# A change to a kernel

A Trainium2 kernel in raw Bass. Each change is traced through the code before it is run; then its result is given, and at the end why.

## The inputs

From the reference program:

~~~python
D_MODEL = 2048
BATCH = 1
SEQ = 256
DEPTH = 1
MIX_WIDTH = D_MODEL
ATTN_WIDTH = MIX_WIDTH // 2
LRU_WIDTH = MIX_WIDTH - ATTN_WIDTH
HEAD_DIM = 64
N_Q_HEADS = ATTN_WIDTH // HEAD_DIM
N_KV_HEADS = 4
Q_PER_KV = N_Q_HEADS // N_KV_HEADS
WINDOW = 128
BLOCK = 128
ROPE_THETA = 10000.0
LRU_BLOCK = 64
N_LRU_BLOCKS = LRU_WIDTH // LRU_BLOCK
CONV_WIDTH = 4
CONV_PAD_LEFT = 2
CONV_PAD_RIGHT = CONV_WIDTH - 1 - CONV_PAD_LEFT
LRU_C = 8.0
PEER_HEADS = 8
PEER_QDIM = 256
PEER_HALF = PEER_QDIM // 2
N_KEYS = 128
N_EXPERTS = N_KEYS * N_KEYS
PEER_TOPK = 16
PEER_CHUNK = 128
EPS = 1e-6
NEG = -1e30
Q_COLS = N_Q_HEADS * HEAD_DIM
KV_COLS = N_KV_HEADS * HEAD_DIM
IN_COLS = Q_COLS + 2 * KV_COLS + 2 * LRU_WIDTH
DEPTH_2 = 2
N_A_LAYERS = DEPTH_2 // 2
N_B_LAYERS = DEPTH_2 - N_A_LAYERS
SSD_EXPAND = 2
SSD_D_INNER = SSD_EXPAND * D_MODEL
SSD_HEAD_DIM = 64
SSD_N_HEADS = SSD_D_INNER // SSD_HEAD_DIM
SSD_N_GROUPS = 8
SSD_HEADS_PER_GROUP = SSD_N_HEADS // SSD_N_GROUPS
def setup_inputs(seed=0):
    out = dict(first_inputs(seed))
    for name, value in second_inputs(seed + 1).items():
        if name != "x":
            out[name + "_2"] = value
    return out
def setup_inputs(seed=0):
    import zlib
    import numpy as np
    out = dict(_drawn_inputs(seed))
    spreads = {}
    factors = {'sink': 8.0,
     'fwd_ba': 8.0,
     'fwd_bx': 8.0,
     'bwd_ba': 8.0,
     'bwd_bx': 8.0,
     'g_attn_out': 4.927,
     'g_lru_out': 5.356,
     'g_ffn': 8.0,
     'ada_b_2': 6.647,
     'ln_g_2': 3.938,
     'ln_b_2': 4.016,
     'a_conv_b_2': 8.0,
     'a_D_2': 8.0,
     'a_norm_g_2': 8.0}
    for name, (base, spread) in spreads.items():
        noise = np.random.default_rng([zlib.crc32(name.encode()), seed]).standard_normal(out[name].shape)
        drawn = base * np.exp(spread * noise) if base else spread * noise
        out[name] = __import__('jax').numpy.asarray(drawn.astype(out[name].dtype))
    for name, factor in factors.items():
        out[name] = (out[name] * factor).astype(out[name].dtype)
    return out
~~~

## The kernel

This version passes the check below. Parts that the changes do not touch are left out, as marked.

~~~python
from contextlib import ExitStack
import numpy as np
import concourse.bass as bass
from concourse import mybir
ALU = mybir.AluOpType
ACT = mybir.ActivationFunctionType
AX = mybir.AxisListType
F32 = mybir.dt.float32
F32R = mybir.dt.float32r
BF16 = mybir.dt.bfloat16
U32 = mybir.dt.uint32
ds = bass.ds
P = 128
S = 256
TT = S // P
D = 2048
KC = D // P
TILE = 1024
# ... lines 19 to 24 left out
LRU = 1024
LC = LRU // P
# ... lines 27 to 32 left out
DI = 4096
SG, SN, SHEADS = 8, 128, 64
XC = DI // P
BC = XC + 2 * SG
# ... lines 37 to 46 left out
PC = Columns()
# ... lines 48 to 55 left out
CC = Columns()
# ... lines 57 to 70 left out
FIRST_BODY = {}
BODIES = 0
for _name, _n in STREAM:
    FIRST_BODY[_name] = BODIES
# ... lines 75 to 90 left out
        self.eng, self.sem, self.n = eng, sem, 0
# ... lines 92 to 98 left out
    def wait(self, back=0):
# ... lines 100 to 111 left out
def build(nc, a, out):
    ctx = ExitStack()
    with ctx:
# ... lines 115 to 119 left out
        def sem(name):
            if name not in names:
                names[name] = ctx.enter_context(nc.semaphore(name))
            return names[name]
        PS = psum("PS", [P, 8, 512])
# ... lines 125 to 136 left out
        xt_hi = sb("xt_hi", [P, KC, S], F32R)
        xt_lo = sb("xt_lo", [P, KC, S], F32R)
        raw = sb("raw", [P, 4, TILE])
        w_hi = sb("w_hi", [P, 4, TILE], F32R)
        w_lo = sb("w_lo", [P, 4, TILE], F32R)
# ... lines 142 to 146 left out
        pc = sb("pc", [P, PC.n])
# ... lines 148 to 155 left out
        ones = cc[:, CC["ones"]:CC["ones"] + P]
        mixer = ExitStack()
        rr = sb("rr", [P, 2, LC, S], F32, mixer)
        convT = sb("convT", [P, LC, S], F32, mixer)
        gateT = sb("gateT", [P, LC, S], F32, mixer)
# ... lines 161 to 171 left out
        y_hi = sb("y_hi", [P, KC, S], F32R, mixer)
        y_lo = sb("y_lo", [P, KC, S], F32R, mixer)
# ... lines 174 to 185 left out
        rstdb = xtmp
# ... lines 187 to 234 left out
        xbc = sb("xbc", [P, BC, S], F32, ssd)
# ... lines 236 to 250 left out
        zt = sb("zt", [P, 2, S], F32, ssd)
# ... lines 252 to 282 left out
        last = ExitStack()
# ... lines 284 to 294 left out
        hi_done, lo_done, tile_used = sem("hi_done"), sem("lo_done"), sem("tile_used")
# ... lines 296 to 298 left out
        xt_turned, xt_hi_done, xt_lo_done = sem("xt_turned"), sem("xt_hi_done"), sem("xt_lo_done")
        act_free, dve_free = sem("act_free"), sem("dve_free")
        ACT_BLOCKS = {"gate": 0, "w_pq": 8, "up0": 24, "up1": 56, "up2": 88, "up3": 120, "z": 152, "k2": 184, "q2": 208}
# ... lines 302 to 307 stand in the diff
        block = ctx.enter_context(nc.Block())
        def one(tensor, i):
            return tensor[:, ds(i, 1), :].rearrange("p a s -> p (a s)")
# ... lines 311 to 337 left out
        def _(sp):
            sp.dma_start(X[:, 0, :], a["x"][:, 0, :]).then_inc(x_loaded[0], 16)
            sp.dma_start(pc[:, :], a["pc"]).then_inc(params_loaded, 16)
            sp.dma_start(X[:, 1, :], a["x"][:, 1, :]).then_inc(x_loaded[1], 16)
            sp.dma_start(cc[:, :], a["cc"]).then_inc(consts_loaded, 16)
            def weight(name, j, u, half=0):
                first = name == STREAM[0][0] and type(j) is int
                if not first:
                    sp.wait_ge(lo_done, 4 * (j + FIRST_BODY[name]) + u - 3)
# ... lines 347 to 379 left out
        def _(pool):
            pool.memset(wbd[:, :, :, :], 0.0).then_inc(sem("bd_zero"), 1)
            pool.wait_ge(sem("bd_zero"), 1)
            pool.wait_ge(lo_done, 4)
# ... lines 384 to 391 left out
            def low(body, u):
                pool.wait_ge(hi_done, 4 * body + u + 1)
                pool.tensor_tensor(w_lo[:, u, :], raw[:, u, :], w_hi[:, u, :].bitcast(F32), ALU.subtract)\
                    .then_inc(lo_done, 1)
            def lows(name, start=0, end=None):
                if start == 0:
                    pool.wait_ge(lo_done, 4 * (FIRST_BODY[name] + 1))
# ... lines 399 to 458 left out
        def _(pe):
            def three(o, w_h, w_l, x_h, x_l, start, stop):
                pe.matmul(o, w_h, x_h, start=start, stop=False, skip_group_check=True)
                pe.matmul(o, w_h, x_l, start=False, stop=False, skip_group_check=True)
                return pe.matmul(o, w_l, x_h, start=False, stop=stop, skip_group_check=True)
            def block_product(name, j, b, o, source=(xt_hi, xt_lo)):
                for h in range(2):
                    u = 2 * b + h
                    pe.wait_ge(lo_done, 4 * j + (4 * FIRST_BODY[name] + u + 1))
                    for k in range(8):
                        w = slice(k * P, k * P + P)
                        last = three(o, w_hi[:, u, w], w_lo[:, u, w],
                                     source[0][:, 8 * h + k, :], source[1][:, 8 * h + k, :],
                                     h == 0 and k == 0, h == 1 and k == 7)
                    last.then_inc(tile_used, 1)
# ... lines 474 to 478 left out
            def turned_blocks(name, free, before, n, between=()):
                for h in range(2):
                    pe.wait_ge(lo_done, 4 * FIRST_BODY[name] + h + 1)
# ... lines 482 to 487 left out
                    last.then_inc(tile_used, 1)
# ... lines 489 to 509 left out
            def token_columns(tiles, body0, bank0, kpt, after=None, source=(xt_hi, xt_lo)):
                n = 16 // kpt
                for i in range(n):
                    pe.wait_ge(lo_done, tiles + (body0 * 4 + i + 1))
# ... lines 514 to 525 left out
                    last.then_inc(tile_used, 1)
# ... lines 527 to 549 left out
            def gate_unit(n):
# ... lines 551 to 554 left out
                for c in range(2):
                    last = pe.matmul(PS[:, 6 + n % 2, c * S:c * S + S], wbd[:, kind, 2 * pair + c, :],
                                     convT[:, 2 * pair + c, :], start=True, stop=True)
                last.then_inc(sem("unit_done"), 1)
            def gate_units(tile):
                if tile < 8:
                    gate_unit(2 * tile)
                    gate_unit(2 * tile + 1)
# ... lines 563 to 574 stand in the diff
                pe.wait_ge(sem("rope_done"), 1)
                for tt in range(TT):
                    for c in range(QC // P):
# ... lines 578 to 583 left out
            def scores(n):
                tt, g = steps[n]
                if n:
                    pe.wait_ge(sem("scores_read"), n)
                else:
                    pe.wait_ge(sem("qkT_done"), 2)
                for i in range(2):
                    for par in range(2):
                        h = slice(64 * par, 64 * par + 64)
                        last = pe.matmul(PS[:, par, i * S:i * S + S],
                                         qT[h, 2 * g + i, tt * P:tt * P + P], kT[h, g, :], start=True, stop=True)
                last.then_inc(sem("scores_done"), 1)
            def turn_probs(n):
                pe.wait_ge(sem("probs_done"), n + 1)
                if n:
                    pe.wait_ge(sem("pT_done"), n)
                for i in range(4):
                    for kc in range(2):
                        last = pe.transpose(PS[:, 4 + i // 2, ((i % 2) * 2 + kc) * P:((i % 2) * 2 + kc + 1) * P],
                                            pr[:, i, kc * P:kc * P + P], ident)
                last.then_inc(sem("p_turned"), 1)
            def values(n):
                tt, g = steps[n]
                pe.wait_ge(sem("pT_done"), n + 1)
                if n:
                    pe.wait_ge(sem("attn_out"), n)
                for i in range(4):
                    for kc in range(2):
                        last = pe.matmul(PS[:, 6, i * HD:i * HD + HD], pT[:, 2 * i + kc, :],
# ... lines 613 to 668 stand in the diff
            out_tile(31, (1,)).then_inc(tile_used, 1)
            pe.wait_ge(sem("x1_done"), 1)
            pe.wait_ge(sem("diag_done"), 3)
            turn(1, lambda tt: diag[:, tt, :])
            turned_blocks("w_pq", act_free, ACT_BLOCKS["w_pq"], 1)
            pe.wait_ge(sem("keys_loaded"), 16)
            pe.wait_ge(act_free, 2 + ACT_BLOCKS["w_pq"] + 16)
# ... lines 676 to 681 left out
            def up_body(name, j):
                for b in range(2):
                    pe.wait_ge(act_free, 2 * j + (ACT_BLOCKS[name] + b + 1))
# ... lines 685 to 713 left out
            def up_stage(quarter, n_before):
# ... lines 715 to 717 left out
                def spread_body(j, added=0):
                    for b in range(2):
# ... lines 720 to 722 left out
                        pe.wait_ge(act_free, 2 * j + (ACT_BLOCKS[up] + b + 1))
# ... lines 724 to 733 left out
            def down_tile(name, j, u, half, start=False, stop=False, last_block=None, rows=(1, 0)):
                pe.wait_ge(lo_done, 4 * (j + FIRST_BODY[name]) + u + 1)
                pe.wait_ge(stage_lo_done, 4 * j + (CHUNKS[name] + u + 1))
                for tt in rows:
                    if tt == 0 and last_block:
                        pe.wait_ge(act_free, last_block)
# ... lines 740 to 749 left out
            def down_stage(quarter, n_before, spreading, sums):
# ... lines 751 to 754 left out
                def body(j, half, **at_end):
                    for u in range(4):
# ... lines 757 to 759 left out
                        down_tile(down, j, u, half).then_inc(tile_used, 1)
                def first_body(half):
                    for u in range(4):
# ... lines 763 to 769 left out
                        down_tile(down, 8 * half, u, half, start=u == 0, last_block=last_block).then_inc(tile_used, 1)
# ... lines 771 to 781 left out
                for u in range(4):
                    if spreading and u < 2:
                        spread_parts(14 + u, n_before, u, 4 + 2 * u)
                    down_tile(down, 7, u, 0, stop=u == 3).then_inc(tile_used, 1)
# ... lines 786 to 797 left out
                for u in range(4 if quarter < 3 else 2):
                    down_tile(down, 15, u, 1, stop=u == 3).then_inc(tile_used, 1)
                if quarter == 3:
                    down_tile(down, 15, 2, 1, rows=(0,))
                    down_tile(down, 15, 3, 1, stop=True, rows=(0,)).then_inc(sem("first_rows"), 1)
                    down_tile(down, 15, 2, 1, rows=(1,)).then_inc(tile_used, 1)
                    down_tile(down, 15, 3, 1, stop=True, rows=(1,)).then_inc(tile_used, 1)
# ... lines 805 to 846 left out
            def first_group():
                pe.wait_ge(sem("conv_read"), 2 + XC + SG + 1)
# ... lines 849 to 867 left out
            for n in range(SHEADS):
                g, k = divmod(n, 8)
                h, b = n % 2, n // 2
                if h == 0 and b >= 2:
                    pe.wait_ge(sem("z_taken"), b - 1)
                pe.wait_ge(lo_done, 4 * FIRST_BODY["z"] + n + 1)
                for kk in range(8):
                    w = slice(kk * P, kk * P + P)
                    last = three(PS[:, z_bank[b % 2], 0:S], w_hi[:, n % 4, w], w_lo[:, n % 4, w],
                                 xt_hi[:, 8 * h + kk, :], xt_lo[:, 8 * h + kk, :],
                                 h == 0 and kk == 0, h == 1 and kk == 7)
                last.then_inc(tile_used, 1)
                if h:
                    y_pair(b)
                if n == 0:
                    pe.wait_ge(sem("ssd_ready"), 1)
                    pe.wait_ge(dve_free, 2 + DVE_BLOCKS["xbc"] + BC)
                if k == 0 and g + 1 < SG:
# ... lines 886 to 892 stand in the diff
                if i < XC:
                    pieces = [(i, g * 512, 2 * tt + g, tt) for tt in range(TT) for g in range(2)]
                else:
                    part, pair = divmod(i - XC, XC // 2)
                    pieces = [(2 * pair + k, k * 512, 4 + 2 * part + tt, tt) for k in range(2) for tt in rows]
                pe.wait_ge(stage_lo_done, CHUNKS["a_out"] + pieces[-1][0] + 1)
                for chunk, c, bank, tt in pieces:
                    y_h, y_l = (st_hi, st_lo) if chunk < 2 else (a_hi, a_lo)
                    t, o = slice(tt * P, tt * P + P), PS[:, bank, :]
                    pe.matmul(o, y_h[:, chunk, t], w_hi[:, i % 4, c:c + 512], start=chunk == 0, stop=False,
                              skip_group_check=True)
                    pe.matmul(o, y_l[:, chunk, t], w_hi[:, i % 4, c:c + 512], start=False, stop=False,
# ... lines 905 to 913 left out
            pe.wait_ge(sem("cb_done"), SG)
            pe.wait_ge(sem("xd_done"), 2 * SG)
            pe.wait_ge(sem("sums_out"), SG - 1)
            for i in range(4 * NB["a_out"] - 2):
                if i == XC:
                    pe.wait_ge(sem("z_taken"), XC)
                    pe.wait_ge(sem("sums_out"), SG)
                if i == XC + XC // 2:
                    pe.wait_ge(sem("y_added"), XC)
                    pe.wait_ge(sem("gates_out"), 1)
                norm_tile(i).then_inc(tile_used, 1)
                if i == 1:
                    pe.wait_ge(sem("y_added"), XC - 1)
                    group_sum(SG - 1, 5)
                    pe.wait_ge(sem("z_taken"), XC - 1)
# ... lines 929 to 933 left out
            norm_tile(62, (1,)).then_inc(tile_used, 1)
            norm_tile(63, (1,)).then_inc(tile_used, 1)
# ... lines 936 to 938 left out
            pe.wait_ge(act_free, 2 + ACT_BLOCKS["k2"] + 24)
# ... lines 940 to 964 left out
            def head_scores(h):
                pe.wait_ge(act_free, 2 + ACT_BLOCKS["q2"] + 3 * h + 3)
# ... lines 967 to 1014 left out
            def out_tile(i):
                part, pair = OUT_TILES[i]
                pe.wait_ge(lo_done, 4 * FIRST_BODY["b_out"] + i + 1)
                pe.wait_ge(sem("o_low"), 2 * pair + 2)
                for k in range(2):
                    chunk = 2 * pair + k
                    for tt in range(TT):
                        o, t, c = PS[:, 2 * part + tt, :], slice(tt * P, tt * P + P), slice(k * 512, k * 512 + 512)
                        pe.matmul(o, o_hi[:, chunk, t], w_hi[:, i % 4, c], start=chunk == 0, stop=False,
                                  skip_group_check=True)
                        pe.matmul(o, o_lo[:, chunk, t], w_hi[:, i % 4, c], start=False, stop=False,
                                  skip_group_check=True)
                        last = pe.matmul(o, o_hi[:, chunk, t], w_lo[:, i % 4, c], start=False, stop=chunk == DH - 1,
                                         skip_group_check=True)
                last.then_inc(tile_used, 1)
# ... lines 1030 to 1041 left out
        def _(act):
            def high(body, u, first=False):
                act.wait_ge(raw_loaded[u], 16 * (body + 1))
                if not first:
                    act.wait_ge(tile_used, 4 * body + u - 3)
                act.activation(w_hi[:, u, :], raw[:, u, :], ACT.Copy).then_inc(hi_done, 1)
            def bodies(name, evac=None, start=0, n=None, last=False):
                n = NB[name] if n is None else n
                with act.Fori(start, start + n) as j:
                    for u in range(4):
                        if not last:
                            high(j + FIRST_BODY[name] + 1, u)
                        if evac and u % 2 == 1:
                            act.wait_ge(tile_used, 4 * (j + FIRST_BODY[name]) + u + 1)
# ... lines 1056 to 1075 left out
            def root(o, i, scale, eps):
                return act.activation(o, i, ACT.Sqrt, scale=scale, bias=pc[:, PC[eps]:PC[eps] + 1])
            def first_root():
                act.activation(stat[:, 10:11], stat[:, 11:12], ACT.Sqrt)
            act.sem_inc(act_free, 2)
# ... lines 1081 to 1088 left out
            root(stat[:, 2:4], stat[:, 0:2], 1.0 / D, "eps").then_inc(sem("rms_root"), 1)
# ... lines 1090 to 1109 left out
            def decays(step):
# ... lines 1111 to 1113 left out
                if step % (2 * LC) < LC:
                    act.activation(aa[:, dr, c, :], rr[:, dr, c, :], ACT.Exp,
                                   scale=spl[:, 7, dr * LC + c:dr * LC + c + 1]).then_inc(sem("decay_taken"), 1)
                else:
                    if c == 0:
                        act.wait_ge(sem("decay_taken"), LC * (dr + 1))
                    last = act.activation(rr[:, dr, c, :], rr[:, dr, c, :], ACT.Tanh,
                                          scale=spl[:, 6, dr * LC + c:dr * LC + c + 1])
# ... lines 1122 to 1132 left out
            act.wait_ge(tile_used, 4 * f + 12)
            act.wait_ge(sem("unit_done"), 16)
            for tt in range(TT):
                act.activation(qn[:, tt, :], PS[:, 2 + 2 * tt:4 + 2 * tt, :].rearrange("p b n -> p (b n)"), ACT.Copy)\
                    .then_inc(sem("q_out"), 1)
            f = FIRST_BODY["kv"] + 1
            for i in range(8):
                high(f + i // 4, i % 4)
                if i in (3, 6):
                    dr = i // 6
                    act.wait_ge(sem("one_minus_done"), dr + 1)
                    act.activation(rr[:, dr, :, :], rr[:, dr, :, :], ACT.Sqrt,
# ... lines 1145 to 1155 stand in the diff
                if n:
                    act.wait_ge(sem("p_turned"), n)
                act.activation(sm[:, n, 1, :], sm[:, n, 1, :], ACT.Exp).then_inc(sem("sink_exp"), 1)
                for i in range(4):
                    last = act.activation(pr[:, i, :], sc[:, i, :], ACT.Exp, bias=sm[:, n, 0, i:i + 1],
                                          accum_out=sm[:, n, 2, i:i + 1])
                last.then_inc(sem("probs_done"), 1)
            def turned_probs(n):
                act.wait_ge(sem("p_turned"), n + 1)
                if n:
                    act.wait_ge(sem("pv_done"), n)
                act.activation(pT[:, :, :].rearrange("p c s -> p (c s)"), PS[:, 4:6, :].rearrange("p b n -> p (b n)"),
                               ACT.Copy).then_inc(sem("pT_done"), 1)
            def row_squares(tt):
                act.wait_ge(sem("attn_out"), 4 * tt + 4)
# ... lines 1171 to 1211 stand in the diff
                act.activation(PS[:, 2 * tt:2 * tt + 2, :].rearrange("p b n -> p (b n)"),
                               X[:, tt, half * TILE:half * TILE + TILE], ACT.Square,
# ... lines 1214 to 1224 stand in the diff
            high(f + 7, 2)
            half_squares(1, 1)
            act.wait_ge(sem("sums_added"), 1)
            root(stat[:, 2:4], stat[:, 0:2], 1.0 / D, "eps").then_inc(sem("rms_root"), 1)
            high(f + 7, 3)
            turned(1, lambda c: pc[:, PC["g_ffn"] + c:PC["g_ffn"] + c + 1])
            bodies("w_pq", lambda i, b: act.activation(
                one(pqT, i), PS[:, b, 0:S], ACT.Copy).then_inc(act_free, 1))
# ... lines 1233 to 1237 left out
            act.activation(silu_c[:, :], pc[:, PC["cond"]:PC["cond"] + KC], ACT.Silu).then_inc(sem("silu_c_done"), 1)
            first_gelu = lambda i, b: act.activation(
                one(hid0, i), PS[:, b, 0:S], ACT.Gelu_apprx_tanh).then_inc(act_free, 1)
# ... lines 1241 to 1245 left out
            act.activation(slot_gate[:, 0, :], PS[:, 4, 0:S], ACT.Copy).then_inc(sem("slot_gate_high"), 1)
            act.activation(iota2[:, :, :], cc[:, CC["iota"]:CC["iota"] + NK].unsqueeze(2).to_broadcast([P, NK, 2]),
                           ACT.Copy)
            act.activation(slotsT[:, :, :], PS[:, 2:4, 0:S], ACT.Copy).then_inc(sem("route_over"), 1)
# ... lines 1250 to 1253 left out
            def up_stage(quarter):
                f = FIRST_BODY[f"up{quarter}"]
                def gelu(i, b, body):
                    act.wait_ge(tile_used, 4 * body + 2 * b + 2)
                    act.activation(one(hid[quarter % 2], i), PS[:, b, 0:S], ACT.Gelu_apprx_tanh).then_inc(act_free, 1)
# ... lines 1259 to 1274 left out
            def down_stage(quarter, more=False):
                f = FIRST_BODY[f"down{quarter}"]
                def body(j, first_chunk):
# ... lines 1278 to 1307 left out
            root(stat[:, 2:4], stat[:, 0:2], 1.0 / D, "eps").then_inc(sem("rms_root"), 1)
# ... lines 1309 to 1313 left out
            def silu(i, b):
                act.wait_ge(sem("conv_done"), i + 1)
                act.activation(one(xbc, i), cbuf[:, b, :], ACT.Silu,
                               bias=pc[:, ds(i + PC["a_conv_b"], 1)]).then_inc(sem("conv_read"), 1)
# ... lines 1318 to 1323 left out
            act.activation(w_dt_hi[:, :, :], w_dt[:, :, :], ACT.Copy).then_inc(sem("w_dt_high"), 1)
# ... lines 1325 to 1412 left out
            for t in range(48):
# ... lines 1414 to 1416 left out
                if 27 <= t < 27 + KC:
# ... lines 1418 to 1421 left out
                    act.activation(xt2_hi[:, c, :], PS[:, 4 + c % 4, 0:S], ACT.Identity,
                                   scale=mod[:, 64 + c:65 + c], bias=mod[:, 48 + c:49 + c]).then_inc(xt_hi_done, 1)
# ... lines 1424 to 1475 left out
        def _(dve):
            link = Chain(dve, dve_link)
            def low(body, u):
                dve.wait_ge(hi_done, 4 * body + u + 1)
                dve.tensor_tensor(w_lo[:, u, :], raw[:, u, :], w_hi[:, u, :].bitcast(F32), ALU.subtract)\
                    .then_inc(lo_done, 1)
# ... lines 1482 to 1532 left out
            def row_norms(n):
                dve.wait_ge(sem("rms_root"), n)
                link(dve.reciprocal(stat[:, 12:14], stat[:, 2:4]))
                for tt in range(TT):
                    last = dve.tensor_scalar(diag[:, tt, :], ident, stat[:, 12 + tt:13 + tt], None, ALU.mult)
                last.then_inc(sem("diag_done"), 1)
# ... lines 1539 to 1603 left out
            def drive(dr):
                x = ii[:, dr, :, :]
                dve.wait_ge(sem("root_done"), dr + 1)
                link(dve.scalar_tensor_tensor(wide(x), wide(x), 0.5, wide(rr[:, dr, :, :]), ALU.mult, ALU.mult))
            def scan(dr):
                a0, u0, o0 = wide(aa[:, dr, :, :]), wide(ii[:, dr, :, :]), wide(rr[:, dr, :, :])
                if dr:
                    a0, u0, o0 = a0[:, ::-1], u0[:, ::-1], o0[:, ::-1]
                link(dve.tensor_tensor_scan(o0, a0, u0, 0.0, ALU.mult, ALU.add))
# ... lines 1613 to 1634 left out
            def maxima(n):
                tt, g = steps[n]
                dve.wait_ge(sem("scores_done"), n + 1)
                if n:
                    dve.wait_ge(sem("probs_done"), n)
                window = cw[:, CW["window"] + tt * S:CW["window"] + (tt + 1) * S].unsqueeze(1).to_broadcast([P, 4, S])
                dve.scalar_tensor_tensor(sc[:, :, :], banks(0, 2).rearrange("p (h s) -> p h s", s=S),
                                         HD ** -0.5, window, ALU.mult, ALU.add).then_inc(sem("scores_read"), 1)
                dve.wait_ge(sem("scores_read"), n + 1)
                link(dve.tensor_reduce(sm[:, n, 0, :], sc[:, :, :], AX.X, ALU.max))
                link(dve.tensor_tensor(sm[:, n, 0, :], sm[:, n, 0, :], sinkb[:, 4 * g:4 * g + 4], ALU.max))
                link(dve.tensor_tensor(sm[:, n, 1, :], sinkb[:, 4 * g:4 * g + 4], sm[:, n, 0, :], ALU.subtract))
                dve.tensor_scalar(sm[:, n, 0, :], sm[:, n, 0, :], -1.0, None, ALU.mult).then_inc(sem("max_done"), 1)
            def head_rows(n):
                tt, g = steps[n]
                dve.wait_ge(sem("probs_done"), n + 1)
                link(dve.tensor_tensor(sm[:, n, 1, :], sm[:, n, 1, :], sm[:, n, 2, :], ALU.add))
                link(dve.reciprocal(sm[:, n, 1, :], sm[:, n, 1, :]))
                dve.wait_ge(sem("pv_done"), n + 1)
                o = yn[:, tt, g * S:(g + 1) * S].rearrange("p (i r d) -> p r i d", i=2, r=2)
                dve.tensor_tensor(o, PS[:, 6, 0:S].rearrange("p (r i d) -> p r i d", r=2, i=2),
                                  sm[:, n, 1, :].rearrange("p (r i) -> p r i", r=2).unsqueeze(3)
# ... lines 1657 to 1695 stand in the diff
            f = FIRST_BODY["w_out"] + 1
# ... lines 1697 to 1708 stand in the diff
                    add_columns(t - 17, 0)
            dve.wait_ge(sem("first_rows"), 1)
            add_columns(0, 1)
            dve.wait_ge(tile_used, 4 * FIRST_BODY["w_out"] + 32)
            add_columns(1, 1)
            low(f + 7, 2)
# ... lines 1715 to 1718 left out
            row_norms(3)
# ... lines 1720 to 1817 left out
            def up_stage(quarter, n_before, next_spread=None):
# ... lines 1819 to 1821 left out
                def body(j):
# ... lines 1823 to 1868 left out
            def down_stage(quarter, n_before=0, spreading=False, sums=False, products=True, next_spread=None, more=False):
# ... lines 1870 to 1872 left out
                def body(j, first_chunk, half):
# ... lines 1874 to 1917 left out
                dve.wait_ge(tile_used, 4 * FIRST_BODY["xbc"])
# ... lines 1919 to 1924 left out
            dve.wait_ge(act_free, 2 + ACT_BLOCKS["up0"] + EB)
            dve.wait_ge(lo_done, 4 * (FIRST_BODY["up1"] + 1))
# ... lines 1927 to 1931 left out
            dve.wait_ge(act_free, 2 + ACT_BLOCKS["up3"] + EB)
# ... lines 1933 to 1953 left out
            def convolved_body(j):
                for b in range(2):
                    i = 2 * j + b
                    dve.wait_ge(tile_used, 4 * j + (4 * FIRST_BODY["xbc"] + 2 * b + 2))
# ... lines 1958 to 2007 left out
            with dve.Fori(22, NB["xbc"]) as j:
# ... lines 2009 to 2013 left out
            def mixed(n):
                g = n // 8
                dve.wait_ge(sem("decays_taken"), n + 1)
# ... lines 2017 to 2033 stand in the diff
                link(dve.tensor_tensor(sq[:, 0:2, :], sq[:, 0:2, :], sq[:, 2:4, :], ALU.add))
                dve.tensor_tensor(sq[:, 0, :], sq[:, 0, :], sq[:, 1, :], ALU.add).then_inc(sem("chunks_summed"), 1)
            def inverted_sum(g, bank=2):
                dve.wait_ge(sem("group_summed"), g + 1)
                o = rg[:, S * g:S * g + S]
                dve.tensor_scalar(o, PS[:, bank, 0:S], 1.0 / 512, LN_EPS, ALU.mult, ALU.add).then_inc(sem("sums_out"), 1)
                dve.wait_ge(sem("sums_out"), g + 1)
                dve.reciprocal(o, o).then_inc(sem("root_inverted"), 1)
            def norm_chunk(c):
# ... lines 2043 to 2045 left out
                dve.scalar_tensor_tensor(xbc[:, c, :], xbc[:, c, :], pc[:, PC["norm_g"] + c:PC["norm_g"] + c + 1],
                                         rg[:, S * g:S * g + S], ALU.mult, ALU.mult).then_inc(sem("ssd_normed"), 1)
            def chunk_low(c):
                dve.wait_ge(stage_hi_done, CHUNKS["a_out"] + c + 1)
                dve.wait_ge(sem("ssd_normed"), c + 1)
                if c < 2:
                    o, y_h = st_lo[:, c, :], st_hi[:, c, :]
                else:
                    o, y_h = a_lo[:, c, :], a_hi[:, c, :]
                dve.tensor_tensor(o, xbc[:, c, :], y_h.bitcast(F32), ALU.subtract).then_inc(stage_lo_done, 1)
            mixed(0)
# ... lines 2057 to 2064 stand in the diff
                if n % 2 == 0 and n:
                    add(n // 2 - 1)
                if k == 2 and g + 1 < SG:
                    scaled_group(g + 1)
                if k == 4 and g:
# ... lines 2070 to 2083 stand in the diff
                mod_add(84, 12, 0, 7).then_inc(sem("mod_done"), 1)
                dve.wait_ge(sem("mod_done"), 8)
                link.post(dve.tensor_scalar(mod[:, 32:48], mod[:, 32:48], 1.0, None, ALU.add))
# ... lines 2087 to 2090 left out
            def part_product(part, tt):
# ... lines 2092 to 2095 left out
                else:
                    dve.wait_ge(tile_used, 4 * f + (32, 48, 64)[part])
# ... lines 2098 to 2254 left out
            def add_part(part):
                c = slice(part * 512, part * 512 + 512)
                dve.wait_ge(tile_used, 4 * f + (7, 8, 12, 16)[part])
# ... lines 2258 to 2306 left out
def lay_out(i):
    f = np.float32
    c = np.ascontiguousarray
    def columns(v):
        return v.reshape(-1, P).T
    def blocks(w):
        n = w.shape[1] // P
        return c(w.reshape(2, 8, P, n, P).transpose(3, 0, 2, 1, 4)).reshape(2 * n, P, TILE)
# ... lines 2315 to 2317 left out
    o = {}
    o["x"] = c(i["x"].reshape(TT, P, D).transpose(1, 0, 2))
    o["q"] = c(w_in[:, :q_end]).reshape(KC, P, TILE)
# ... lines 2321 to 2328 stand in the diff
    v = i["v_emb"][0].reshape(NK, NK, 2, TILE)
    o["v_emb"] = c(v.transpose(1, 2, 0, 3)).reshape(2 * NK, P, TILE)
    o["xbc"] = blocks(a_in[:, DI:DI + BC * P])
    o["z"] = blocks(a_in[:, :DI])
    o["w_dt"] = c(a_in[:, DI + BC * P:].reshape(KC, P, SHEADS).transpose(1, 0, 2))
    w = i["a_out_w_2"][0].reshape(XC, P, D)
    narrow = w[:, :, TILE:].reshape(XC // 2, 2, P, 2, 512).transpose(3, 0, 2, 1, 4).reshape(XC, P, TILE)
    o["a_out"] = c(np.concatenate([w[:, :, :TILE], narrow]))
# ... lines 2337 to 2354 left out
    pc = np.zeros((P, PC.n), f)
# ... lines 2356 to 2419 left out
~~~

## The check

Each version is built for the chip and then run in the instruction-level simulator with its race detector on. The run must end, and the outputs must be finite and agree with the reference within bounds. A version can fail by a data race, a semaphore race, a deadlock, NaN or inf, wrong values, a read of memory that it has not written, or a refusal by the build. The simulator fills memory that was never written with NaN and refuses most reads of bytes that still belong to an earlier tile. The race detector takes semaphore waits and drains, with what follows from them, as order. Queue order serves between TensorE's matmuls and transposes, except in the row-tile case below; on another engine it does not order a compute instruction's write after an earlier compute instruction's read, whatever the distance. It also counts as data races, when nothing orders them, two engines on one PSUM bank and 32-partition quadrant, reads included; two matmuls from different row tiles of one tiling mode into one bank and quadrant; and two Pool instructions in which different Q7 cores both read or both write the same 16 partitions, the cores being counted from each operand's start partition. A wait on an engine's compute instruction covers its earlier compute instructions. Most reads of SBUF or PSUM bytes last written under another tensor's name are refused, padding included.

## Change 1, to the kernel above

~~~diff
--- before.py
+++ after.py
@@ -302,6 +302,9 @@
         DVE_BLOCKS = {"rec": 0, "xbc": 8}
         CHUNKS = {"down0": 0, "down1": 64, "down2": 128, "down3": 192, "a_out": 256}
         z_bank = (7, 4)
+        SCORES_AT = (3, 4, 6, 7, 8, 10, 11, 12)
+        TURN_AT = tuple(s + 2 for s in SCORES_AT)
+        VALUES_AT = tuple(s + 3 for s in SCORES_AT)
         PIECE_AT = {0: 0, 1: 1, 4: 2, 8: 3}
         GATE_UNITS = [(kind, pair) for kind in (0, 2, 1, 3) for pair in range(LC // 2)]
         dve_link = sem("dve_link")
@@ -563,12 +566,18 @@
             token_columns(0, FIRST_BODY["q"], 2, 1, after=gate_units)
             token_columns(0, FIRST_BODY["kv"], 0, 2)
             steps = [(tt, g) for tt in range(TT) for g in range(NKV)]
-            def gate_block(b):
-                if b < 2:
+            def gate_half(s):
+                b, h = divmod(s, 2)
+                if h == 0 and b < 2:
                     pe.wait_ge(sem("q_out"), 2)
-                else:
+                elif h == 0:
                     pe.wait_ge(act_free, ACT_BLOCKS["gate"] + b + 1)
-                block_product("gate", b // 2, b % 2, PS[:, 2 + b % 2, 0:S])
+                pe.wait_ge(lo_done, 4 * FIRST_BODY["gate"] + s + 1)
+                for k in range(8):
+                    w = slice(k * P, k * P + P)
+                    last = three(PS[:, 2 + b % 2, 0:S], w_hi[:, s % 4, w], w_lo[:, s % 4, w],
+                                 xt_hi[:, 8 * h + k, :], xt_lo[:, 8 * h + k, :], h == 0 and k == 0, h == 1 and k == 7)
+                last.then_inc(tile_used, 1)
             def turn_heads():
                 pe.wait_ge(sem("q_out"), 2)
                 pe.wait_ge(sem("unit_read"), 16)
@@ -613,56 +622,52 @@
                                          kvn[:, kc, NKV * HD + g * HD:NKV * HD + g * HD + HD],
                                          start=kc == 0, stop=kc == 1, skip_group_check=True)
                 last.then_inc(sem("pv_done"), 1)
-            for b in range(8):
-                gate_block(b)
-                if b == 0:
+            for s in range(16):
+                gate_half(s)
+                if s == 2:
                     turn_heads()
-                if b >= 3:
-                    values(b - 3)
-                if b >= 2:
-                    turn_probs(b - 2)
-                if b >= 1:
-                    scores(b - 1)
-            values(5)
-            turn_probs(6)
-            scores(7)
-            values(6)
-            turn_probs(7)
-            pe.wait_ge(sem("lru_squared"), 1)
-            for c in range(LC):
-                last = pe.matmul(PS[:, 7, 0:S], ones, rr[:, 1, c, :], start=c == 0, stop=c == LC - 1)
-            last.then_inc(sem("lru_summed"), 1)
-            values(7)
+                if s in VALUES_AT:
+                    values(VALUES_AT.index(s))
+                if s in TURN_AT:
+                    turn_probs(TURN_AT.index(s))
+                if s in SCORES_AT:
+                    scores(SCORES_AT.index(s))
+            def recurrent_sum():
+                pe.wait_ge(sem("y_low"), LC)
+                pe.wait_ge(sem("lru_squared"), 1)
+                for c in range(LC):
+                    last = pe.matmul(PS[:, 7, 0:S], ones, rr[:, 1, c, :], start=c == 0, stop=c == LC - 1)
+                last.then_inc(sem("lru_summed"), 1)
             def out_tile(t, rows=range(TT)):
                 half, m = t // 16, t % 16
                 pe.wait_ge(lo_done, 4 * FIRST_BODY["w_out"] + t + 1)
                 if half == 0:
                     pe.wait_ge(sem("y_low"), m + 1)
-                chunk = (m + LC) % KC
                 for tt in rows:
                     for g in range(2):
                         o = PS[:, 4 * half + 2 * tt + g, :]
                         t_, c = slice(tt * P, tt * P + P), slice(g * 512, g * 512 + 512)
-                        pe.matmul(o, y_hi[:, chunk, t_], w_hi[:, t % 4, c], start=m == 0, stop=False,
+                        pe.matmul(o, y_hi[:, m, t_], w_hi[:, t % 4, c], start=m == 0, stop=False,
                                   skip_group_check=True)
-                        pe.matmul(o, y_lo[:, chunk, t_], w_hi[:, t % 4, c], start=False, stop=False,
+                        pe.matmul(o, y_lo[:, m, t_], w_hi[:, t % 4, c], start=False, stop=False,
                                   skip_group_check=True)
-                        last = pe.matmul(o, y_hi[:, chunk, t_], w_lo[:, t % 4, c], start=False, stop=m == 15,
+                        last = pe.matmul(o, y_hi[:, m, t_], w_lo[:, t % 4, c], start=False, stop=m == 15,
                                          skip_group_check=True)
                 return last
-            pe.wait_ge(act_free, 2 + ACT_BLOCKS["gate"] + 8)
-            pe.wait_ge(sem("scores_read"), 8)
-            for t in range(4):
-                out_tile(t).then_inc(tile_used, 1)
             pe.wait_ge(sem("diag_done"), 2)
-            pe.wait_ge(sem("lru_root"), 1)
             for c in range(LC):
                 for tt in range(TT):
                     last = pe.matmul(PS[:, 4 + c // 2, (c % 2) * S + tt * P:(c % 2) * S + tt * P + P],
                                      yn[:, tt, c * P:c * P + P], diag[:, tt, :], start=True, stop=True)
-            last.then_inc(sem("y_turned"), 1)
-            for t in range(4, 30):
+                last.then_inc(sem("y_turned"), 1)
+            pe.wait_ge(act_free, 2 + ACT_BLOCKS["gate"] + 8)
+            pe.wait_ge(sem("scores_read"), 8)
+            for t in range(30):
+                if t == 16:
+                    pe.wait_ge(sem("lru_root"), 1)
                 out_tile(t).then_inc(tile_used, 1)
+                if t == 4:
+                    recurrent_sum()
             out_tile(30, (0,))
             out_tile(31, (0,)).then_inc(sem("first_rows"), 1)
             out_tile(30, (1,)).then_inc(tile_used, 1)
@@ -886,7 +891,7 @@
                     turn_group(g + 1)
                 if k == 4 and g + 1 < SG:
                     cb_group(g + 1)
-                if k == 5 and g:
+                if k == (6 if g + 1 < SG else 5) and g:
                     group_sum(g - 1)
             def norm_tile(i, rows=range(TT)):
                 pe.wait_ge(lo_done, 4 * FIRST_BODY["a_out"] + i + 1)
@@ -1145,11 +1150,12 @@
                                    bias=pc[:, PC["tiny"]:PC["tiny"] + 1]).then_inc(sem("root_done"), 1)
             act.wait_ge(tile_used, 4 * f + 4)
             act.activation(kvn[:, :, :], PS[:, 0:2, :], ACT.Copy).then_inc(sem("kv_out"), 1)
-            def gate_block(b):
-                body = FIRST_BODY["gate"] + b // 2
-                for u in (2 * (b % 2), 2 * (b % 2) + 1):
-                    high(body + 1, u)
-                act.wait_ge(tile_used, 4 * body + 2 * (b % 2) + 2)
+            def gate_half(s):
+                b, h = divmod(s, 2)
+                high(FIRST_BODY["gate"] + s // 4 + 1, s % 4)
+                if h == 0:
+                    return
+                act.wait_ge(tile_used, 4 * FIRST_BODY["gate"] + s + 1)
                 act.activation(gateT[:, b, :], PS[:, 2 + b % 2, 0:S], ACT.Copy).then_inc(act_free, 1)
             def probs(n):
                 act.wait_ge(sem("max_done"), n + 1)
@@ -1171,41 +1177,36 @@
                 act.activation(y_scrap, yn[:, tt, :], ACT.Square, accum_out=stat[:, tt:tt + 1])\
                     .then_inc(sem("y_squared"), 1)
             y_scrap = kT[:, :, :].rearrange("p g s -> p (g s)")
-            for b in range(8):
-                gate_block(b)
-                if b == 0:
+            for s in range(16):
+                gate_half(s)
+                if s == 2:
                     act.wait_ge(sem("qk_turned"), 1)
                     act.activation(qT[:, :, :].rearrange("p c s -> p (c s)"),
                                    PS[:, 4:8, :].rearrange("p b n -> p (b n)"), ACT.Copy).then_inc(sem("qkT_done"), 1)
                     act.activation(kT[:, :, :].rearrange("p c s -> p (c s)"),
                                    PS[:, 0:2, :].rearrange("p b n -> p (b n)"), ACT.Copy).then_inc(sem("qkT_done"), 1)
-                if b >= 2:
-                    turned_probs(b - 2)
-                if b >= 1:
-                    probs(b - 1)
-            act.wait_ge(act_free, 2 + ACT_BLOCKS["gate"] + 8)
-            flat_gate = gateT[:, :, :].rearrange("p c s -> p (c s)")
-            act.activation(flat_gate, flat_gate, ACT.Gelu_apprx_tanh).then_inc(sem("gate_done"), 1)
-            turned_probs(6)
-            probs(7)
-            act.wait_ge(sem("y_mixed"), 1)
-            act.activation(rr[:, 1, :, :], convT[:, :, :], ACT.Square).then_inc(sem("lru_squared"), 1)
-            turned_probs(7)
-            act.wait_ge(sem("lru_summed"), 1)
-            root(rstdb[:, 0, :], PS[:, 7, 0:S], 1.0 / LRU, "eps").then_inc(sem("lru_root"), 1)
-            act.wait_ge(sem("scores_done"), 8)
-            row_squares(0)
-            def recurrent_high(c):
-                act.wait_ge(sem("y_lru_done"), c + 1)
-                act.activation(y_hi[:, LC + c, :], convT[:, c, :], ACT.Copy).then_inc(sem("y_high"), 1)
-            for c in range(4):
-                recurrent_high(c)
+                if s in TURN_AT:
+                    turned_probs(TURN_AT.index(s))
+                if s in SCORES_AT:
+                    probs(SCORES_AT.index(s))
+                if s == 13:
+                    first_root()
+                    act.wait_ge(sem("scores_done"), 8)
+                    row_squares(0)
             act.wait_ge(sem("y_squared"), 1)
             row_squares(1)
             act.wait_ge(sem("y_squared"), 2)
             root(stat[:, 2:4], stat[:, 0:2], 1.0 / QC, "eps").then_inc(sem("rms_root"), 1)
-            for c in range(4, LC):
-                recurrent_high(c)
+            for c in range(LC):
+                act.wait_ge(sem("y_turned"), c + 1)
+                act.activation(y_hi[:, c, :], PS[:, 4 + c // 2, (c % 2) * S:(c % 2) * S + S], ACT.Copy,
+                               scale=pc[:, PC["g_attn"] + c:PC["g_attn"] + c + 1]).then_inc(sem("y_high"), 1)
+            act.wait_ge(act_free, 2 + ACT_BLOCKS["gate"] + 8)
+            flat_gate = gateT[:, :, :].rearrange("p c s -> p (c s)")
+            act.activation(flat_gate, flat_gate, ACT.Gelu_apprx_tanh).then_inc(sem("gate_done"), 1)
+            def recurrent_high(c):
+                act.wait_ge(sem("y_lru_done"), c + 1)
+                act.activation(y_hi[:, LC + c, :], convT[:, c, :], ACT.Copy).then_inc(sem("y_high"), 1)
             f = FIRST_BODY["w_out"] + 1
             def half_squares(tt, half, before=0):
                 act.wait_ge(sem("x_half"), before + 2 * half + tt + 1)
@@ -1214,11 +1215,14 @@
                                accum_out=stat[:, 14 * half + tt:14 * half + tt + 1]).then_inc(sem("x_squared"), 1)
             for t in range(30):
                 high(f + t // 4, t % 4)
-                if t == 3:
-                    act.wait_ge(sem("y_turned"), 1)
+                if t == 1:
+                    act.wait_ge(sem("y_mixed"), 1)
+                    act.activation(rr[:, 1, :, :], convT[:, :, :], ACT.Square).then_inc(sem("lru_squared"), 1)
+                if t == 4:
+                    act.wait_ge(sem("lru_summed"), 1)
+                    root(rstdb[:, 0, :], PS[:, 7, 0:S], 1.0 / LRU, "eps").then_inc(sem("lru_root"), 1)
                     for c in range(LC):
-                        act.activation(y_hi[:, c, :], PS[:, 4 + c // 2, (c % 2) * S:(c % 2) * S + S], ACT.Copy,
-                                       scale=pc[:, PC["g_attn"] + c:PC["g_attn"] + c + 1]).then_inc(sem("y_high"), 1)
+                        recurrent_high(c)
                 if t in (20, 21):
                     half_squares(t - 20, 0)
             half_squares(0, 1)
@@ -1657,39 +1661,30 @@
                                   .to_broadcast([P, 2, 2, HD]), ALU.mult).then_inc(sem("attn_out"), 1)
             def both_directions():
                 link(dve.tensor_tensor(rr[:, 0, :, :], rr[:, 0, :, :], rr[:, 1, :, :], ALU.add))
-            gate_work = {1: lambda: scan(0), 2: lambda: drive(1), 3: lambda: scan(1), 4: both_directions}
-            for b in range(8):
-                for u in (2 * (b % 2), 2 * (b % 2) + 1):
-                    low(FIRST_BODY["gate"] + b // 2 + 1, u)
-                if b >= 1:
-                    maxima(b - 1)
-                if b >= 3:
-                    head_rows(b - 3)
-                if b in gate_work:
-                    gate_work[b]()
+            gate_work = {2: lambda: scan(0), 5: lambda: drive(1), 8: lambda: scan(1), 14: both_directions}
+            for s in range(16):
+                low(FIRST_BODY["gate"] + s // 4 + 1, s % 4)
+                if s in VALUES_AT:
+                    head_rows(VALUES_AT.index(s))
+                if s in SCORES_AT:
+                    maxima(SCORES_AT.index(s))
+                if s in gate_work:
+                    gate_work[s]()
+            row_norms(2)
+            for c in range(LC):
+                dve.wait_ge(sem("y_high"), c + 1)
+                dve.scalar_tensor_tensor(y_lo[:, c, :], PS[:, 4 + c // 2, (c % 2) * S:(c % 2) * S + S],
+                                         pc[:, PC["g_attn"] + c:PC["g_attn"] + c + 1],
+                                         y_hi[:, c, :].bitcast(F32), ALU.mult, ALU.subtract).then_inc(sem("y_low"), 1)
             dve.wait_ge(sem("gate_done"), 1)
             dve.tensor_tensor(convT[:, :, :], rr[:, 0, :, :], gateT[:, :, :], ALU.mult).then_inc(sem("y_mixed"), 1)
-            head_rows(5)
-            maxima(7)
-            head_rows(6)
-            dve.wait_ge(sem("lru_root"), 1)
-            link(dve.reciprocal(rstdb[:, 1, :], rstdb[:, 0, :]))
             def recurrent_scaled(c):
                 dve.scalar_tensor_tensor(convT[:, c, :], convT[:, c, :], pc[:, PC["g_lru"] + c:PC["g_lru"] + c + 1],
                                          rstdb[:, 1, :], ALU.mult, ALU.mult).then_inc(sem("y_lru_done"), 1)
             def recurrent_low(c):
-                dve.wait_ge(sem("y_high"), c + 1)
+                dve.wait_ge(sem("y_high"), LC + c + 1)
                 dve.tensor_tensor(y_lo[:, LC + c, :], convT[:, c, :], y_hi[:, LC + c, :].bitcast(F32), ALU.subtract)\
                     .then_inc(sem("y_low"), 1)
-            for c in range(4):
-                recurrent_scaled(c)
-            head_rows(7)
-            for c in range(4):
-                recurrent_scaled(4 + c)
-                recurrent_low(c)
-            row_norms(2)
-            for c in range(4, LC):
-                recurrent_low(c)
             def add_columns(tt, half):
                 x = X[:, tt, half * TILE:half * TILE + TILE]
                 dve.tensor_tensor(x, x, banks(4 * half + 2 * tt, 2), ALU.add).then_inc(sem("x_half"), 1)
@@ -1697,12 +1692,13 @@
             for t in range(30):
                 low(f + t // 4, t % 4)
                 if t == 4:
+                    dve.wait_ge(sem("lru_root"), 1)
+                    link(dve.reciprocal(rstdb[:, 1, :], rstdb[:, 0, :]))
+                    recurrent_scaled(0)
                     for c in range(LC):
-                        dve.wait_ge(sem("y_high"), LC + c + 1)
-                        dve.scalar_tensor_tensor(y_lo[:, c, :], PS[:, 4 + c // 2, (c % 2) * S:(c % 2) * S + S],
-                                                 pc[:, PC["g_attn"] + c:PC["g_attn"] + c + 1],
-                                                 y_hi[:, c, :].bitcast(F32), ALU.mult, ALU.subtract)\
-                            .then_inc(sem("y_low"), 1)
+                        if c + 1 < LC:
+                            recurrent_scaled(c + 1)
+                        recurrent_low(c)
                 if t in (17, 18):
                     if t == 17:
                         dve.wait_ge(tile_used, 4 * FIRST_BODY["w_out"] + 16)
@@ -2017,17 +2013,18 @@
                 dve.wait_ge(sem("cb_done"), g + 1)
                 e = ex[:, n % 4, :]
                 dve.tensor_tensor(e, e, cbm[:, g % 2, :], ALU.mult).then_inc(sem("mixed"), 1)
+            def gate(c):
+                dve.wait_ge(act_free, c + (2 + ACT_BLOCKS["z"] + 1))
+                z = zt[:, c % 2, :]
+                dve.scalar_tensor_tensor(z, z, 1.0, PS[:, z_bank[c % 2], 0:S], ALU.add, ALU.mult)\
+                    .then_inc(sem("z_taken"), 1)
             def add(c):
                 dve.wait_ge(sem("y_product"), 2 * c + 2)
                 dve.scalar_tensor_tensor(xbc[:, c, :], xbc[:, c, :], pc[:, PC["skip"] + c:PC["skip"] + c + 1],
                                          PS[:, 5 + c % 2, 0:S], ALU.mult, ALU.add).then_inc(sem("y_added"), 1)
-                dve.wait_ge(act_free, c + (2 + ACT_BLOCKS["z"] + 1))
-                z = zt[:, c % 2, :]
-                dve.scalar_tensor_tensor(z, z, 1.0, PS[:, z_bank[c % 2], 0:S], ALU.add, ALU.mult)\
-                    .then_inc(sem("z_taken"), 1)
                 dve.wait_ge(sem("y_added"), c + 1)
                 dve.wait_ge(sem("z_taken"), c + 1)
-                dve.scalar_tensor_tensor(xbc[:, c, :], xbc[:, c, :], 0.5, z, ALU.mult, ALU.mult)\
+                dve.scalar_tensor_tensor(xbc[:, c, :], xbc[:, c, :], 0.5, zt[:, c % 2, :], ALU.mult, ALU.mult)\
                     .then_inc(sem("y_gated"), 1)
             def chunk_sums(g):
                 dve.wait_ge(sem("group_squared"), g + 1)
@@ -2057,8 +2054,15 @@
             dve.wait_ge(lo_done, 4 * (FIRST_BODY["z"] + 1))
             for n in range(SHEADS):
                 g, k = divmod(n, 8)
+                if n % 2 == 0 and n:
+                    gate(n // 2 - 1)
                 if n + 1 < SHEADS:
                     mixed(n + 1)
+                if n == 62:
+                    chunk_low(0)
+                    chunk_low(1)
+                if n == 63:
+                    inverted_sum(SG - 2)
                 low(FIRST_BODY["z"] + n // 4 + 1, n % 4)
                 if n % 4:
                     ada_product("z", n // 4, n % 4 - 1, ada_z, ada_acc_z)
@@ -2070,14 +2074,12 @@
                     chunk_sums(g - 1)
                 if k == 6 and g + 1 < SG:
                     masked_group(g + 1)
-                if k == 7 and g:
+                if k == 7 and g and g < SG - 1:
                     inverted_sum(g - 1)
                 if n in (59, 60, 61):
                     norm_chunk(2 * n - 118)
                     norm_chunk(2 * n - 117)
-                if n == 62:
-                    chunk_low(0)
-                    chunk_low(1)
+            gate(XC - 1)
             add(XC - 1)
             chunk_sums(SG - 1)
             def modulation_done():
@@ -2321,8 +2323,7 @@
     o["kv"] = c(w_in[:, q_end:kv_end].reshape(8, 2, P, 512).transpose(0, 2, 1, 3)).reshape(8, P, TILE)
     o["gate"] = blocks(w_in[:, kv_end:kv_end + LRU])
     o["rec"] = blocks(w_in[:, kv_end + LRU:])
-    w = i["w_out"][0].reshape(KC, P, 2, TILE)
-    o["w_out"] = c(np.concatenate([w[LC:], w[:LC]]).transpose(2, 0, 1, 3)).reshape(2 * KC, P, TILE)
+    o["w_out"] = c(i["w_out"][0].reshape(KC, P, 2, TILE).transpose(2, 0, 1, 3)).reshape(2 * KC, P, TILE)
     o["w_pq"] = blocks(i["w_pq"][0])
     u = i["u_emb"][0].reshape(NK, NK, 2, 8, P)
     o["u_emb"] = c(u.transpose(1, 2, 4, 3, 0)).reshape(2 * NK, P, TILE)
~~~

### Trace

1. The hunks in order.
- Constants: SCORES_AT = 3,4,6,7,8,10,11,12; TURN_AT = 5,6,8,9,10,12,13,14; VALUES_AT = 6,7,9,10,11,13,14,15.
- PE `gate_half(s)`: one weight tile per step into bank 2 + b % 2; waits on `q_out`, `act_free`, `lo_done`.
- PE main loop: 16 steps, `turn_heads` at s = 2; `recurrent_sum` (bank 7) at t = 4 behind `y_low` 8; chunk = m; y turn (banks 4–7) before all `out_tile`, `y_turned` per chunk; `lru_root` wait at t = 16.
- PE `group_sum(g - 1)` at k = 6, except k = 5 for g = 7.
- ACT `gate_half(s)`.
- ACT loop: `first_root()` and `row_squares(0)` at s = 13; the `y_hi` copies and the Gelu follow the loop.
- ACT t loop: Square at t = 1, root and `recurrent_high` at t = 4.
- DVE loop: `head_rows`, `maxima`, `row_norms(2)`, `y_lo` per chunk; `recurrent_low` waits for `y_high` 8 + c + 1.
- DVE t = 4: reciprocal, scaled and low.
- DVE `gate(c)` split out of `add(c)`.
- DVE z loop: `gate`, `chunk_low`, `inverted_sum(6)` placed ahead of `low`.
- DVE tail: `gate(31)`.
- Layout: `w_out` unrotated.

2. Weight stream, G = 4·FIRST_BODY["gate"]. PE step s waits `lo_done` G+s+1 and leaves `tile_used` G+s+1. ACT `high` at s waits `tile_used` 4·body+u−3 = G+s+1. DVE `low` at s waits `hi_done` G+s+5, and PE needs that tile only at step s+4. The wait `act_free` b+1 (start value 2) means the copy of block b−2, made at ACT s = 2b−3. Banks 2 and 3 are guarded as before.

3. Does the attention pipeline cycle? n = 0: PE s=3 `scores(0)` needs `qkT_done` 2 (ACT s=2, behind `qk_turned` from PE s=2). DVE s=3 runs `maxima(0)`, ACT s=3 `probs(0)`. PE s=5 `turn_probs(0)`, ACT s=5 `turned_probs(0)`, PE s=6 `values(0)`, DVE s=6 `head_rows(0)`.
n = 1: PE s=4 `scores(1)` needs `scores_read` 1. ACT s=4 `probs(1)` waits `p_turned` 1, from PE s=5. PE s=5 first runs `gate_half(5)` (h = 1, only `lo_done` G+6, DVE s=1), then needs `probs_done` 1. Both come from earlier steps, so it proceeds.
ACT s=6 `turned_probs(1)` needs `pv_done` 1 and `p_turned` 2, both PE s=6, whose `act_free` 4 comes from ACT s=3.
PE s=8 needs `act_free` 5 (ACT s=5), `lo_done` G+9 (DVE s=4), `probs_done` 3 (ACT s=6), `pT_done` 2 (ACT s=6), `scores_read` 4 (DVE s=7). ACT s=7 `probs(3)` waits `p_turned` 3 from this step; DVE s=7 needs only `hi_done` from the start of ACT s=7 and `probs_done` 3. No cycle.
Last: ACT s=12 `probs(7)` waits `p_turned` 7, from PE s=13, which needs `pT_done` 6 and `probs_done` 7 (ACT s=12 earlier, s=11) and `attn_out` 5 (DVE s=11). PE s=15 `values(7)` needs `pT_done` 8 (ACT s=14) and `attn_out` 7 (DVE s=14). All are met.

4. Does `head_rows(n)` read `sm[:, n, 1]` after its Exp? It waits `probs_done` n+1, a later ACT instruction, which covers it. `sm` is indexed by n, so placing `head_rows` before `maxima` shares nothing.

5. `row_squares(0)` at s = 13 writes `kT`: `scores_done` 8 orders it after the last read; `attn_out` 4 comes from DVE s=10. `row_squares(1)` waits `y_squared` 1. `first_root()` reads `stat[:, 11]` and writes `stat[:, 10]`. Its other calls and the writer of column 11 are left out.

6. The y turn writes banks 4–7 after `diag_done` 2. That follows `rms_root` 2, `y_squared` 2 and `attn_out` 8, which covers the reads of bank 6. `values(7)` waited `pT_done` 8, covering banks 4 and 5; `qkT_done` 2 covers the copy from bank 7. The first writes are ordered.

7. Do the readers meet the writer in a bank? Chunks 0 and 1 both lie in bank 4 (`4 + c // 2`), columns 0–255 and 256–511. `y_turned` now rises after each chunk. ACT c = 0 does `act.wait_ge(sem("y_turned"), c + 1)`, passes at 1, and reads bank 4 columns 0–255 on all 128 partitions. PE goes straight to c = 1, with no wait in its loop, and writes bank 4 columns 256–511. Before the change `last.then_inc(sem("y_turned"), 1)` stood after all eight chunks, which ordered every copy after every write. The Trainium skill, "PSUM — Partial Sum Buffer", states that two engines on one bank and quadrant collide even at disjoint columns, so guarding must go by bank. PE's c = 1 matmuls and ACT's c = 0 read are unordered; the same holds for c = 2, 4, 6 in banks 5, 6, 7.

8. The DVE side of the same banks. DVE c = 0 waits `y_high` 1 and reads bank 4; ACT c = 1 waits only `y_turned` 2 and reads bank 4 too. Nothing orders these two reads, and reads count under the check. The old code had a similar ACT/DVE pairing, so this one is weighed less, but step 7 is new with this change.

9. Later banks. `out_tile` into banks 0–3 waits `act_free` 10 and `scores_read` 8. `recurrent_sum` waits `y_low` 8, covering both readers of bank 7. `y_high` 9–16 comes from `recurrent_high`, matching LC + c + 1; `y_low` m+1 matches chunk m, and the unrotated `w_out` matches. At t = 16 `lru_root` frees bank 7. Chain: ACT t=1 needs `y_mixed`, after `gate_done`; PE t=4 needs `lru_squared`; PE t=8 needs `y_low` 9 from DVE t=4. None depends on a later step.

10. The SSD loop. `gate(c)` at n = 2c+2 needs `act_free` for z block c, after PE n = 2c+1; PE waits `z_taken` b−1 at n = 2b. `zt` slot reuse depends on ACT lines left out. `group_sum(6)` at PE n = 61 precedes `inverted_sum(6)` at DVE n = 63; for g < 7 PE n = 8g+6 precedes DVE n = 8g+7. `sums_out` keeps its order. The waits in `group_sum` and `y_pair` are left out.

11. Weighing. No cycle shows in steps 2–5 or 9–10, and no new operand is illegal. The first fault is step 7: TensorE writing chunk 1 into bank 4 while ScalarE reads chunk 0 there, unordered on every schedule. Step 8 would follow in the same place. A data race is expected.

Verdict before the run: it fails with a data race (chance of passing: 25 in 100).

### Result

The version failed with a data race.

~~~text
PsumBankConflict: PSUM bank conflict (core 0): Activation READ(PS) and the earlier PE WRITE(PS) both use PSUM bank 4, partitions 0-31, and nothing orders them: the earlier instruction is PE instruction #1308 and engine Activation is only synchronized with PE instructions through #1306.
Prior Instruction I-3320 :  PE Matmult out=[dt.float32@PS_set+2432:[[4096, 128], [1, 128]]] in=[dt.float32@diag_set+128:[[256, 128], [1, 128]], dt.float32@qn_set+1152:[[2048, 128], [1, 128]]] start_tensor_calc=True stop_tensor_calc=True tile_size=(128, 128) tile_position=(0, 0)  update:S[y_turned]++1
Current Instruction I-14207 : ACT Activation wait:S[y_turned]>=1 out=[dt.float32r@y_hi_set:[[4096, 128], [1, 256]]] in=[dt.float32@PS_set+2048:[[4096, 128], [1, 256]], 0, dt.float32@pc_set+80:[[607, 128], [1, 1]], 0] func=ActivationFunctionType.Copy  update:S[y_high]++1
~~~

## Trying a fix

Step 7 names this fault: PE #1308 writes chunk 1 at 2432, ACT reads chunk 0 at 2048, covered through #1306. Step 8's reads need curing too: the old t = 4 `hi_done` wait ordered them. Both readers must wait for the whole bank, chunk pair by pair.

~~~diff
--- before.py
+++ after.py
@@ -1199,5 +1199,5 @@
             root(stat[:, 2:4], stat[:, 0:2], 1.0 / QC, "eps").then_inc(sem("rms_root"), 1)
             for c in range(LC):
-                act.wait_ge(sem("y_turned"), c + 1)
+                act.wait_ge(sem("y_turned"), 2 * (c // 2) + 2)
                 act.activation(y_hi[:, c, :], PS[:, 4 + c // 2, (c % 2) * S:(c % 2) * S + S], ACT.Copy,
                                scale=pc[:, PC["g_attn"] + c:PC["g_attn"] + c + 1]).then_inc(sem("y_high"), 1)
@@ -1673,5 +1673,5 @@
             row_norms(2)
             for c in range(LC):
-                dve.wait_ge(sem("y_high"), c + 1)
+                dve.wait_ge(sem("y_high"), 2 * (c // 2) + 2)
                 dve.scalar_tensor_tensor(y_lo[:, c, :], PS[:, 4 + c // 2, (c % 2) * S:(c % 2) * S + S],
                                          pc[:, PC["g_attn"] + c:PC["g_attn"] + c + 1],
~~~

ACT now enters a bank only after both PE chunks there, and DVE only after both ACT reads there. Each wait counts 2, 4, 6, 8, which the unchanged producers reach without the waiting engine, so no cycle arises. PE reuses bank 7 after `y_low` 8 and the others after `lru_root`. The remaining risk is a later fault that this one hid, above all in the reordered SSD loop, whose waits are partly left out. Chance of passing: 82 in 100.

The patched version passed the check.

The run confirms that the two longer waits clear the reported pair; the patched version was not run on a chip. The patch cures the fault: in this turn each of banks 4 to 7 is used by one engine at a time, TensorE's writes included, while work on different banks may still overlap. No run tested the VectorE line alone, so only the code supports it. One `y_turned` increment after all eight chunks, with ScalarE waiting for 1, would also order ScalarE's reads after the writes, but TensorE's writes to one bank could then no longer overlap ScalarE's reads of another.

## Why change 1 failed

The rule comes from the message and from the Trainium skill, "PSUM — Partial Sum Buffer": two engines on one bank and quadrant collide even at disjoint columns, with an error status and mostly wrong data for colliding readers. A run on a chip would be harmed whenever the two accesses overlap in time (not run).

The trace in hindsight. The verdict before the run was right, and step 7 decided it. Step 8's fault, VectorE c = 0 against ScalarE c = 1, is real by the code, though no run reported it. Its discount, "The old code had a similar ACT/DVE pairing, so this one is weighed less", argued from the passing code without asking what ordered the old pair. The likeness was false: in the old code VectorE's reads at `t == 4` came after `low(f + t // 4, t % 4)`, whose `hi_done` wait is met by ScalarE's `high` at t = 4, issued after all eight copies at `t == 3`. The old pair was ordered and the new one was not.

Step 3's claim that DVE s=7 needs only `hi_done` and `probs_done` 3 is too narrow: `head_rows(1)` also waits `pv_done` 2 and `maxima(3)` waits `scores_done` 4. Both come from PE s=7, so the finding of no cycle stands. Steps 5 and 10 rested on left-out lines (`stat` column 11, `zt` reuse, `group_sum`, `y_pair`); the patched version leaves that code unchanged and passes, which settles those doubts for the simulator only.

To carry over. When a single end-of-loop increment over PSUM writes is split into per-chunk increments, check which chunks share a bank and 32-partition quadrant, and order each engine's accesses there before or after those of the other engines. Check the same for a second engine that reads there behind the first.
